# A change to a kernel

A Trainium2 kernel in Tile for eight cores. Each change is traced through the code before it is run; then its result is given, and at the end why.

## The inputs

From the reference program:

~~~python
D_MODEL = 1024
BATCH = 1
SEQ = 512
DEPTH = 1
RET_HEADS = 4
RET_V_DIM = D_MODEL // 2 // RET_HEADS
RET_QK_DIM = RET_V_DIM // 2
RET_CHUNK = 128
ATT_HEAD_DIM = 64
ATT_HEADS = D_MODEL // 2 // ATT_HEAD_DIM
DILATED_CONFIGS = ((128, 1), (512, 4), (2048, 16))
N_EXPERTS = 16
EC_CAPACITY_FACTOR = 2
D_FF_EXPERT = 2048
RET_QK_W = RET_HEADS * RET_QK_DIM
RET_V_W = RET_HEADS * RET_V_DIM
ATT_W = ATT_HEADS * ATT_HEAD_DIM
MIX_WIDTH = RET_V_W + ATT_W
IN_PROJ_WIDTH = 2 * RET_QK_W + 2 * RET_V_W + 3 * ATT_W
RMS_EPS = 1e-6
GN_EPS = 1e-5
MASK_VALUE = -1e30
kernel_name = "hybrid_retention_dilated_attn_ec_moe"
_drawn_inputs = setup_float32
def setup_float32(seed: int = 0) -> dict:
    key = jax.random.key(0)
    ks = jax.random.split(key, 20)
    f32 = jnp.float32
    D, F, E = D_MODEL, D_FF_EXPERT, N_EXPERTS
    nrm = lambda k, shape, s: jax.random.normal(k, shape, f32) * s
    base_logit = jnp.log(2.0 ** (5.0 + jnp.arange(RET_HEADS, dtype=f32)) - 1.0)
    return {
        "x": nrm(ks[0], (BATCH, SEQ, D), 1.0),
        "c": nrm(ks[1], (BATCH, D), 1.0),
        "w_ada": nrm(ks[2], (DEPTH, D, 6 * D), 0.5 * D ** -0.5),
        "b_ada": nrm(ks[3], (DEPTH, 6 * D), 0.01),
        "g_pre_mix": 1.0 + nrm(ks[4], (DEPTH, D), 0.01),
        "g_post_mix": 1.0 + nrm(ks[5], (DEPTH, D), 0.01),
        "g_pre_ffn": 1.0 + nrm(ks[6], (DEPTH, D), 0.01),
        "g_post_ffn": 1.0 + nrm(ks[7], (DEPTH, D), 0.01),
        "w_in": nrm(ks[8], (DEPTH, D, IN_PROJ_WIDTH), D ** -0.5),
        "ret_decay_fwd": base_logit[None] + nrm(ks[9], (DEPTH, RET_HEADS), 0.1),
        "ret_decay_bwd": base_logit[None] + nrm(ks[10], (DEPTH, RET_HEADS), 0.1),
        "w_out": nrm(ks[11], (DEPTH, MIX_WIDTH, D), MIX_WIDTH ** -0.5),
        "w_router": nrm(ks[12], (DEPTH, D, E), D ** -0.5),
        "w_gate_e": nrm(ks[13], (DEPTH, E, D, F), D ** -0.5),
        "w_up_e": nrm(ks[14], (DEPTH, E, D, F), D ** -0.5),
        "w_down_e": nrm(ks[15], (DEPTH, E, F, D), F ** -0.5),
    }
def setup_float32(seed=0):
    import zlib
    import numpy as np
    out = dict(_drawn_inputs(seed))
    spreads = {}
    factors = {'g_pre_mix': 4.082, 'g_post_mix': 3.37, 'g_post_ffn': 8.0}
    for name, (base, spread) in spreads.items():
        noise = np.random.default_rng([zlib.crc32(name.encode()), seed]).standard_normal(out[name].shape)
        drawn = base * np.exp(spread * noise) if base else spread * noise
        out[name] = __import__('jax').numpy.asarray(drawn.astype(out[name].dtype))
    for name, factor in factors.items():
        out[name] = (out[name] * factor).astype(out[name].dtype)
    return out
def setup_inputs():
    return {k: jnp.asarray(v).astype(jnp.bfloat16) for k, v in setup_float32(0).items()}
~~~

## The kernel

This version passes the check below.

~~~python
import math
import concourse.bass as bass
from concourse import mybir
BF = mybir.dt.bfloat16
F32 = mybir.dt.float32
I32 = mybir.dt.int32
A = mybir.AluOpType
AF = mybir.ActivationFunctionType
AX = mybir.AxisListType
KB = 1024
NW = 7
CHUNKS = ((0, 512), (512, 256), (768, 256))
DEPTH = 4
def input_shard_spec():
    m = ("core_a", "core_b", "hbm")
    return {
        "w_ada": (None, None, m),
        "b_ada": (None, m),
        "w_gate_e": (None, m, None, None),
        "w_up_e": (None, m, None, None),
        "w_down_e": (None, m, None, None),
    }
def kernel(tc, ins, outs):
    nc = tc.nc
    out = outs[0]
    G = [list(range(8))]
    pid_sp = nc.sync.partition_id()
    pid_v = nc.vector.partition_id()
    nsync = mybir.DependencyInfo(mybir.DependencyClass.Sync, mybir.DependencyReason.DATA)
    with (
        tc.sbuf_pool(name="big", bufs=1) as big,
        tc.sbuf_pool(name="per", bufs=1) as per,
        tc.psum_pool(name="ps", bufs=8) as pp,
    ):
        def at(off, shape, dt, name):
            return big.tile(shape, dt, name=name, offset=off)
        def psum(name, dt=F32, n=512):
            return pp.tile([128, n], dt, name=name, tag="ps")
        G0, U0, G1, U1, D = 0, 32 * KB, 64 * KB, 96 * KB, 128 * KB
        o = U1
        vecs = at(o, [128, 128], BF, "vecs"); o += 256
        vecT = at(o, [128, 32], F32, "vecT"); o += 128
        cbT = at(o, [128, 14], F32, "cbT"); o += 64
        cvec = at(o, [14, 128], BF, "cvec"); o += 256
        csl = at(o, [128, 8, 2], BF, "csl"); o += 32
        cf = at(o, [128, 4, 8], F32, "cf"); o += 128
        wada = [at(o + 4096 * i, [128, 8, 256], BF, f"wada{i}") for i in range(3)]
        sbs = [at(o + 2 * KB * i, [128, 512], F32, f"sbs{i}") for i in range(4)]
        rbs = [at(o + 8 * KB + 2 * KB * i, [128, 512], F32, f"rbs{i}") for i in range(2)]; o += 12 * KB
        rbs += [at(o + 8 * KB + 2 * KB * i, [128, 512], F32, f"rbs{2 + i}") for i in range(2)]
        xh = [at(o + 4 * KB * i, [128, 2, 1024], BF, f"x{i}") for i in range(2)]
        vf = at(o, [128, 4, 192], F32, "vf")
        vh = at(o + 3 * KB, [128, 4, 128], BF, "vh")
        vl = at(o + 4 * KB, [128, 4, 128], BF, "vl")
        sg = at(o + 5 * KB, [128, 4, 64], F32, "sg")
        bvb = at(o + 6 * KB, [128, 192], F32, "bvb")
        brow = at(o + 6912, [2, 192], F32, "brow"); o += 8 * KB
        win = at(o, [128, 8, NW * 64], BF, "win"); o += 7 * KB
        dS = at(o, [128, 7, 128], F32, "dS"); o += 3584
        onf = at(o, [128, 128], F32, "onf"); o += 512
        assert o <= 128 * KB
        o = G1
        whq = [[at(o + 2 * KB * i + 256 * k, [128, 128], BF, f"whq{i}{k}") for k in range(8)] for i in range(2)]
        wlq = [[at(o + 4 * KB + 2 * KB * i + 256 * k, [128, 128], BF, f"wlq{i}{k}") for k in range(8)] for i in range(2)]
        o += 8 * KB
        whv = [at(o + 384 * k, [128, 192], BF, f"whv{k}") for k in range(8)]; o += 3 * KB
        wlv = [at(o + 384 * k, [128, 192], BF, f"wlv{k}") for k in range(8)]; o += 3 * KB
        xTp = [at(o + 2048 * k, [128, 2, 512], BF, f"xT{k}") for k in range(4)]; o += 8 * KB
        sqs = [at(o + 2 * KB + 2 * KB * i, [128, 1024], BF, f"sqs{i}") for i in range(2)]
        rbc = at(o, [128, 512], F32, "rbc"); o += 2 * KB
        assert o <= 96 * KB
        o = D
        wout = at(o, [128, 8, 1024], BF, "wout"); o += 16 * KB
        qk = [at(o + 2 * KB * i, [128, 512], F32, f"qk{i}") for i in range(2)]
        rth = [at(o + KB * i, [128, 512], BF, f"rth{i}") for i in range(4)]; o += 4 * KB
        qkh = [at(o + KB * i, [128, 512], BF, f"qkh{i}") for i in range(2)]; o += 2 * KB
        qkl = [at(o + KB * i, [128, 512], BF, f"qkl{i}") for i in range(2)]; o += 2 * KB
        ry1 = at(o, [128, 4, 128], F32, "ry1"); o += 2 * KB
        ry2 = at(o, [128, 4, 64], F32, "ry2"); o += KB
        yr1 = at(o, [64, 8, 128], F32, "yr1"); o += 4 * KB
        yr2 = at(o, [64, 8, 64], F32, "yr2"); o += 2 * KB
        oh = o
        pth = [at(o + KB * i, [128, 4, 128], BF, f"pth{i}") for i in range(2)]; o += 2 * KB
        ptl = [at(o + KB * i, [128, 4, 128], BF, f"ptl{i}") for i in range(2)]; o += 2 * KB
        rtl = [at(o + KB * i, [128, 512], BF, f"rtl{i}") for i in range(4)]; o += 4 * KB
        h2a = at(oh, [128, 4, 1024], BF, "h2a")
        ob = o
        bstr = at(o, [128, 7, 128], F32, "bstr"); o += 3584
        dstr = at(o, [128, 7, 128], F32, "dstr"); o += 3584
        orow_ = o
        grow = [at(o + 2 * KB * i, [128, 512], F32, f"grow{i}") for i in range(3)]
        yn = at(o + 6 * KB, [64, 8, 64], F32, "yn")
        xrow = at(o + 8 * KB, [128, 512], BF, "xrow")
        xoT = at(o + 9 * KB, [128, 8, 64], BF, "xoT")
        yTh = at(o + 10 * KB, [128, 8, 64], BF, "yTh")
        yTl = at(o + 11 * KB, [128, 8, 64], BF, "yTl")
        wx = at(o + 12 * KB, [128, 8, 16], F32, "wx")
        wxl = at(o + 12 * KB + 512, [128, 2, 8, 16], BF, "wxl")
        prm = at(o + 13 * KB, [128, 128], F32, "prm")
        wr = at(o + 13 * KB + 512, [128, 8, 16], BF, "wr")
        slot = at(o + 13 * KB + 768, [128, 64], F32, "slot")
        assert o + 14 * KB <= 192 * KB
        tmp1 = at(oh, [128, 7, 128], F32, "tmp1")
        tmp2 = at(oh + 3584, [128, 7, 128], F32, "tmp2")
        dst = at(o, [128, 7, 128], F32, "dst_a")
        dst2 = at(o + 3584, [128, 7, 128], F32, "dst_b")
        dI = at(o + 10 * KB, [128, 128], I32, "dI")
        m01 = at(o + 10 * KB + 512, [128, 256], F32, "m01")
        mg = at(D + 16 * KB, [128, 512], F32, "mg")
        mgT = at(D + 18 * KB, [128, 8, 64], F32, "mgT")
        junk = at(D + 20 * KB, [128, 512], BF, "junk")
        h2r = at(D + 21 * KB, [128, 512], BF, "h2r")
        h2t = at(D + 22 * KB, [128, 512], F32, "h2t")
        thr = at(ob, [128, 7, 128], F32, "thr")
        scr = at(ob + 4 * KB, [128, 512], BF, "scr")
        sel = at(ob + 5 * KB, [128, 4, 2, 64], BF, "sel")
        idb = per.tile([128, 128], BF, name="idb")
        idf = per.tile([128, 128], F32, name="idf")
        moda = per.tile([128, 48], F32, name="moda")
        affa = per.tile([128, 4, 16], F32, name="affa")
        x1f = per.tile([128, 512], F32, name="x1f")
        gvf = per.tile([128, 512], F32, name="gvf")
        selT = per.tile([128, 4, 128], BF, name="selT")
        xeT = per.tile([128, 8, 2, 64], BF, name="xeT")
        hT = per.tile([128, 16, 128], BF, name="hT")
        gat = per.tile([128, 4], F32, name="gat")
        gcol = per.tile([128, 1], F32, name="gcol")
        def warm(n):
            pw = psum("warm")
            for _ in range(n):
                nc.tensor.matmul(pw[:, 0:128], idb[:], idb[:], start=True, stop=True)
        dz = per.tile([128, 2], BF, name="dz")
        nc.sync.dma_start(out=cvec[0:8, :], in_=ins["c"][0].rearrange("(k p) -> k p", p=128))
        nc.sync.dma_start(out=cvec[8:14, :], in_=ins["b_ada"][0].rearrange("(k p) -> k p", p=128))
        nc.scalar.preload_act_table_set("natural_log_exp_and_others")
        wa_src = ins["w_ada"][0].rearrange("(k p) n -> p k n", p=128)
        for i in range(3):
            nc.sync.dma_start(out=wada[i][:], in_=wa_src[:, :, 256 * i:256 * i + 256])
        hr = pid_sp // 2
        for i, nm in enumerate(("ret_decay_fwd", "ret_decay_bwd")):
            nc.sync.dma_start(out=dz[:, i:i + 1], in_=ins[nm][0:1, bass.ds(hr, 1)].to_broadcast([128, 1]))
        x_src = ins["x"][0].rearrange("(p t) d -> p t d", t=4)
        for i in range(2):
            nc.sync.dma_start(out=xh[i][:], in_=x_src[:, 2 * i:2 * i + 2, :])
        for i, nm in enumerate(("g_pre_mix", "g_post_mix", "g_pre_ffn", "g_post_ffn")):
            nc.sync.dma_start(out=vecs[8 * i:8 * i + 8, :], in_=ins[nm][0].rearrange("(k p) -> k p", p=128))
        wi_src = ins["w_in"][0].rearrange("(k p) n -> p k n", p=128)
        offs = (1536 + 64 * pid_sp, 64 * hr, 2048 + 64 * pid_sp, 256 + 64 * hr, 2560 + 64 * pid_sp, 512 + 64 * pid_sp,
                1024 + 64 * pid_sp)
        win_dma = [nc.sync.dma_start(out=win[:, :, 64 * j:64 * j + 64], in_=wi_src[:, :, bass.ds(of, 64)])
                   for j, of in enumerate(offs)]
        wq = []
        def wload(dst, src):
            ins_ = nc.sync.dma_start(out=dst, in_=src)
            if len(wq) >= DEPTH:
                tc.add_manual_dep(ins_.ins, wq[-DEPTH].ins.name, nsync, reason="bounded prefetch depth")
            wq.append(ins_)
        wg = {}
        def load_gu(which, fh, base):
            for k in range(8):
                for e in range(2):
                    src = ins["w_up_e" if which else "w_gate_e"][0, e].rearrange("(k p) f -> p k f", p=128)
                    t = at(base + 2 * KB * (2 * k + e), [128, 1024], BF, f"w{e}{which}{k}{fh}")
                    wload(t[:], src[:, k, 1024 * fh:1024 * fh + 1024])
                    wg[e, which, k, fh] = t
        for dh in range(2):
            nc.sync.dma_start(out=xrow[64 * dh:64 * dh + 64, :],
                              in_=ins["x"][0, bass.ds(pid_sp * 64, 64), 512 * dh:512 * dh + 512])
        load_gu(0, 0, G0)
        nc.sync.dma_start(out=wout[:], in_=ins["w_out"][0].rearrange("(k p) n -> p k n", p=128))
        nc.sync.dma_start(out=wr[:], in_=ins["w_router"][0].rearrange("(k p) n -> p k n", p=128))
        load_gu(1, 0, U0)
        ET = mybir.EngineType
        ms = tc.manual_schedule(engines={ET.PE, ET.Activation, ET.DVE, ET.Pool})
        ms.__enter__()
        with tc.collective(replica_groups=G, shared_outs=[moda[:], yr1[:], yr2[:]], sems=3) as cc:
            eps = per.tile([128, 2], F32, name="eps")
            slt = per.tile([128, 8], F32, name="slt")
            nslope = per.tile([128, 1], F32, name="nslope")
            zf = per.tile([128, 6], F32, name="zf")
            ss = per.tile([128, 4], F32, name="ss")
            rst = per.tile([128, 4], F32, name="rst")
            f2 = lambda t_: t_.rearrange("p a b -> p (a b)")
            def rsqrt(dst_, src, b_):
                nc.scalar.activation(dst_, src, AF.Ln, bias=b_)
                nc.scalar.activation(dst_, dst_, AF.Exp, scale=-0.5)
            nc.gpsimd.memset(onf[:], 1.0)
            nc.gpsimd.affine_select(out=idf[:], in_=onf[:], pattern=[[-1, 128]], base=0, channel_multiplier=1,
                                    compare_op=A.is_equal, fill=0.0)
            nc.gpsimd.iota(dS[:], pattern=[[1, 7], [4, 128]], base=-3, channel_multiplier=-4,
                           allow_small_or_imprecise_dtypes=True)
            nc.gpsimd.iota(dI[:], pattern=[[1, 128]], base=512, channel_multiplier=-1)
            for i in range(8):
                nc.gpsimd.memset(slt[:, i:i + 1], -(2.0 ** -(i + 1)))
            nc.gpsimd.memset(eps[:, 0:1], 1e-6)
            nc.gpsimd.memset(eps[:, 1:2], 1e-5)
            nc.gpsimd.iota(slot[:], pattern=[[1, 64]], base=0, channel_multiplier=0, allow_small_or_imprecise_dtypes=True)
            nc.vector.tensor_copy(idb[:], idf[:])
            pcv = psum("pcv", BF, 1024)
            nc.tensor.transpose(pcv[:, 0:14], cvec[:], idb[0:14, 0:14])
            cT = cbT[:, 0:8]
            nc.vector.tensor_copy(cbT[:], pcv[:, 0:14])
            nc.scalar.activation(cf[:, 0, :], cT, AF.Exp, scale=-1.0)
            nc.scalar.activation(tmp1[:], dS[:], AF.Abs)
            nc.vector.tensor_scalar(cf[:, 0, :], cf[:, 0, :], 1.0, None, A.add)
            nc.vector.reciprocal(cf[:, 1, :], cf[:, 0, :])
            nc.vector.tensor_tensor(cf[:, 2, :], cT, cf[:, 1, :], A.mult)
            nc.vector.tensor_copy(csl[:, :, 0], cf[:, 2, :])
            nc.vector.tensor_tensor(csl[:, :, 1], cf[:, 2, :], csl[:, :, 0], A.subtract)
            nc.vector.tensor_tensor(prm[:, 0:64], idf[:, 0:64], idf[:, 64:128], A.add)
            nc.vector.tensor_copy(prm[:, 64:128], prm[:, 0:64])
            m0 = m01[:, 0:128]
            m1 = m01[:, 128:256]
            ad3 = tmp1[:, 3, :]
            nc.vector.tensor_scalar(tmp2[:], tmp1[:], 64.0, -1e30, A.is_gt, A.mult)
            nc.vector.tensor_single_scalar(dI[:], dI[:], 3, A.bitwise_and)
            nc.vector.tensor_scalar(m0, dI[:], 0.0, None, A.is_equal)
            nc.vector.scalar_tensor_tensor(m0, ad3, 256.0, m0, A.is_le, A.add)
            nc.vector.scalar_tensor_tensor(m0, ad3, 64.0, m0, A.is_le, A.add)
            nc.vector.tensor_scalar(m1, m0, 2.0, math.log(2.0), A.is_ge, A.mult)
            nc.vector.tensor_scalar(tmp2[:, 3, :], m0, 0.0, -1e30, A.is_equal, A.mult)
            nc.vector.tensor_tensor(tmp2[:, 3, :], tmp2[:, 3, :], m1, A.add)
            nc.vector.tensor_scalar(m1, m0, 3.0, math.log(1.5), A.is_ge, A.mult)
            nc.vector.tensor_tensor(tmp2[:, 3, :], tmp2[:, 3, :], m1, A.add)
            pm = psum("pm")
            for ct in range(6):
                for k in range(8):
                    nc.tensor.matmul(pm[:, 2 * ct:2 * ct + 2], wada[ct // 2][:, k, 128 * (ct % 2):128 * (ct % 2) + 128],
                                     csl[:, k, :], start=k == 0, stop=k == 7)
                if ct % 2:
                    warm((13, 13, 10)[ct // 2])
            modm = per.tile([128, 6], F32, name="modm")
            pmv = pm[:, 0:12].rearrange("p (c h) -> p c h", h=2)
            nc.vector.tensor_tensor(modm[:], pmv[:, :, 0], cbT[:, 8:14], A.add)
            mod_ready = nc.vector.tensor_tensor(modm[:], pmv[:, :, 1], modm[:], A.add)
            for d_ in win_dma[3:]:
                tc.add_manual_dep(d_.ins, mod_ready.ins.name, nsync, reason="the modulation's all-gather goes first")
            inc = cc.remote_dma_broadcast_einops(moda[:].rearrange("p (r c) -> p r c", r=8), modm[:],
                                                 remote_sem=cc.sems[0], repeat="R p c -> S p R c")
            cc.wait_inc(cc.sems[0], inc, acquire=[moda[:]])
            z, zn, lg, nlg = zf[:, 0:2], zf[:, 2:4], zf[:, 0:2], zf[:, 4:6]
            nc.vector.tensor_copy(z, dz[:])
            nc.scalar.activation(zn, z, AF.Abs)
            nc.scalar.activation(zn, zn, AF.Exp, scale=-1.0)
            nc.scalar.activation(zn, zn, AF.Ln, bias=1.0)
            nc.vector.scalar_tensor_tensor(lg, z, 0.0, zn, A.min, A.subtract)
            nc.vector.tensor_scalar(nlg, lg, -1.0, None, A.mult)
            nc.vector.tensor_scalar(dst[:], dS[:], 0.0, lg[:, 0:1], A.max, A.mult)
            nc.vector.tensor_scalar(dst2[:], dS[:], 0.0, nlg[:, 1:2], A.min, A.mult)
            nc.vector.tensor_tensor(dst[:], dst[:], dst2[:], A.add)
            xT = [xTp[k // 2][:, k % 2, :] for k in range(8)]
            px = [psum(f"px{i}", BF, 1024) for i in range(4)]
            def x_flip(hx):
                for k in range(8):
                    for t in range(2):
                        c0 = 512 * (k % 2) + 256 * hx + 128 * t
                        nc.tensor.transpose(px[k // 2][:, c0:c0 + 128], xh[hx][:, t, 128 * k:128 * k + 128], idb[:])
            def xsq(t):
                nc.scalar.activation(sqs[t % 2][:], xh[t // 2][:, t % 2, :], AF.Square, scale=1.0 / 32,
                                     accum_out=ss[:, t:t + 1])
            x_flip(0)
            pv = psum("pv", BF, 1024)
            nc.tensor.transpose(pv[:, 0:32], vecs[0:32, :], idb[0:32, 0:32])
            nc.vector.tensor_copy(vecT[:], pv[:, 0:32])
            gpm, gqm, gpf, gqf = (vecT[:, 8 * i:8 * i + 8] for i in range(4))
            x_flip(1)
            xsq(0)
            xsq(1)
            nc.vector.tensor_copy(f2(xTp[0][:]), px[0][:])
            nc.scalar.copy(f2(xTp[1][:]), px[1][:])
            sec = [moda[:, 8 * i:8 * i + 8] for i in range(6)]
            shm, scm, gam, shf, scf, gaf = sec
            sv = per.tile([128, 4, 8], F32, name="sv")
            gv1, s2, shf_, gv2 = (sv[:, i, :] for i in range(4))
            s1 = per.tile([128, 8], F32, name="s1")
            nc.vector.scalar_tensor_tensor(s1[:], scm, 1.0, gpm, A.add, A.mult)
            shb = per.tile([128, 8, 2], BF, name="shb")
            nc.vector.tensor_copy(shb[:, :, 0], shm)
            nc.vector.tensor_tensor(shb[:, :, 1], shm, shb[:, :, 0], A.subtract)
            nc.vector.tensor_copy(f2(xTp[2][:]), px[2][:])
            nc.vector.tensor_copy(f2(xTp[3][:]), px[3][:])
            for wh_, wl_, a, b in ((whq[0], wlq[0], 0, 128), (whq[1], wlq[1], 128, 256), (whv, wlv, 256, 448)):
                for k in range(8):
                    nc.scalar.activation(wh_[k][:], win[:, k, a:b], AF.Identity, scale=s1[:, k:k + 1])
                    nc.vector.scalar_tensor_tensor(wl_[k][:], win[:, k, a:b], s1[:, k:k + 1], wh_[k][:], A.mult,
                                                   A.subtract)
                if a == 128:
                    xsq(2)
                    xsq(3)
                    rsqrt(rst[:], ss[:], eps[:, 0:1])
            nc.gpsimd.tensor_tensor(gv1, gam, gqm, A.mult)
            nc.gpsimd.tensor_scalar(s2, scf, 1.0, None, A.add)
            nc.gpsimd.tensor_tensor(s2, s2, gpf, A.mult)
            nc.gpsimd.tensor_copy(shf_, shf)
            nc.gpsimd.tensor_tensor(gv2, gaf, gqf, A.mult)
            svb = per.tile([128, 2, 32], BF, name="svb")
            svf = sv[:].rearrange("p a b -> p (a b)")
            nc.gpsimd.tensor_copy(svb[:, 0, :], svf)
            nc.gpsimd.tensor_tensor(svb[:, 1, :], svf, svb[:, 0, :], A.subtract)
            b16 = lambda v: v.unsqueeze(2).to_broadcast([128, 8, 16])
            nc.gpsimd.tensor_tensor(wx[:], wr[:], b16(s2), A.mult)
            nc.gpsimd.tensor_copy(wxl[:, 0], wx[:])
            nc.gpsimd.tensor_tensor(wxl[:, 1], wx[:], wxl[:, 0], A.subtract)
            pa = [psum("pa"), psum("pb")]
            pb = psum("pbias")
            pbv = psum("pbv")
            for i in range(2):
                for w in (whq[i], wlq[i]):
                    for k in range(8):
                        nc.tensor.matmul(pa[i][:], w[k][:], xT[k], start=k == 0 and w is whq[i], stop=k == 7 and w is wlq[i])
            for i in range(2):
                for k in range(8):
                    nc.tensor.matmul(pb[:, 2 * i:2 * i + 2], win[:, k, 128 * i:128 * i + 128], shb[:, k, :],
                                     start=k == 0, stop=k == 7)
            pr = psum("pr")
            for t in range(4):
                nc.tensor.matmul(pr[:, 128 * t:128 * t + 128], rst[:, t:t + 1].to_broadcast([128, 128]), idf[:],
                                 start=True, stop=True)
            nc.scalar.copy(rbc[:], pr[:])
            for k in range(8):
                nc.tensor.matmul(pbv[0:2, 0:192], shb[:, k, :], win[:, k, 256:448], start=k == 0, stop=k == 7)
            nc.scalar.copy(brow[:], pbv[0:2, 0:192])
            nc.scalar.activation(dstr[:], dst[:], AF.Exp)
            nc.vector.tensor_copy(nslope[:], slt[:, bass.ds(pid_v, 1)])
            nc.vector.scalar_tensor_tensor(bstr[:], tmp1[:], nslope[:], tmp2[:], A.mult, A.add)
            bc = per.tile([128, 4], F32, name="bc")
            bqk = bc[:, 2:4]
            nc.vector.tensor_copy(bc[:, 0:2], pb[:, 0:4].rearrange("p (i h) -> p i h", h=2)[:, :, 1])
            nc.vector.tensor_tensor(bqk, pb[:, 0:4].rearrange("p (i h) -> p i h", h=2)[:, :, 0], bc[:, 0:2], A.add)
            nc.vector.tensor_scalar(bqk[:, 0:1], bqk[:, 0:1], 0.125, None, A.mult)
            for i in range(2):
                nc.vector.scalar_tensor_tensor(qk[i][:], pa[i][:], 0.125 if i == 0 else 1.0, rbc[:], A.mult, A.mult)
                nc.scalar.activation(qkh[i][:], qk[i][:], AF.Identity, bias=bqk[:, i:i + 1])
            for i in range(2):
                nc.vector.scalar_tensor_tensor(qkl[i][:], qk[i][:], bqk[:, i:i + 1], qkh[i][:], A.add, A.subtract)
            for t in range(4):
                pvv = psum("pvv")
                for k in range(8):
                    for w in (whv, wlv):
                        nc.tensor.matmul(pvv[:, 0:192], xT[k][:, 128 * t:128 * t + 128], w[k][:],
                                         start=k == 0 and w is whv, stop=k == 7 and w is wlv)
                if t == 0:
                    pbb = psum("pbb")
                    nc.tensor.matmul(pbb[:, 0:192], onf[0:2, :], brow[:], start=True, stop=True)
                    nc.scalar.copy(bvb[:], pbb[:, 0:192])
                nc.vector.scalar_tensor_tensor(vf[:, t, :], pvv[:, 0:192], rst[:, t:t + 1], bvb[:], A.mult, A.add)
            nc.scalar.copy(vh[:], vf[:, :, 0:128])
            nc.gpsimd.tensor_tensor(vl[:], vf[:, :, 0:128], vh[:], A.subtract)
            nc.scalar.activation(sg[:], vf[:, :, 128:192], AF.Exp, scale=-1.0)
            nc.scalar.activation(sg[:], sg[:], AF.Ln, bias=1.0)
            nc.scalar.activation(sg[:], sg[:], AF.Exp, scale=-1.0)
            def three(ps_, l0, l1, r0, r1, first=True):
                nc.tensor.matmul(ps_, l0, r0, start=first, stop=False)
                nc.tensor.matmul(ps_, l1, r0, start=False, stop=False)
                nc.tensor.matmul(ps_, l0, r1, start=False, stop=True)
            def mkrow(i_, dst_):
                pg = psum("pg")
                for i in range(4):
                    for hl in range(2):
                        for h in range(2):
                            c_ = 8 * i_ + 4 * h + i
                            nc.tensor.matmul(pg[64 * h:64 * h + 64, 128 * i:128 * i + 128],
                                             svb[:, hl, c_:c_ + 1].to_broadcast([128, 64]), idb[:],
                                             start=hl == 0, stop=hl == 1)
                nc.scalar.copy(dst_, pg[:])
            am = per.tile([128, 4, 4], F32, name="am")
            for t in range(4):
                c0, c1 = 128 * t, 128 * t + 128
                prt = psum("prt")
                three(prt[:], qkh[1][64:128, c0:c1], qkl[1][64:128, c0:c1], qkh[0][64:128, :], qkl[0][64:128, :])
                dstrip = f2(dstr[:, 3 - t:7 - t, :])
                rb = rbs[t]
                nc.vector.tensor_tensor(rb[:], prt[:], dstrip, A.mult)
                nc.scalar.copy(rth[t][:], rb[:])
                nc.gpsimd.tensor_tensor(rtl[t][:], rb[:], rth[t][:], A.subtract)
            nc.gpsimd.tensor_tensor(ry1[:, :, 64:128], vf[:, :, 128:192], sg[:], A.mult)
            pscs = []
            for t in range(4):
                c0, c1 = 128 * t, 128 * t + 128
                psc = psum("psc")
                three(psc[:], qkh[0][0:64, c0:c1], qkl[0][0:64, c0:c1], qkh[1][0:64, :], qkl[1][0:64, :])
                pscs.append(psc)
            def att_s(t):
                nc.vector.tensor_tensor(sbs[t][:], pscs[t][:], f2(bstr[:, 3 - t:7 - t, :]), A.add)
                nc.vector.tensor_reduce(am[:, t, 0:1], sbs[t][:], axis=AX.X, op=A.max, negate=True)
            def expo(t):
                nc.scalar.activation(sbs[t][:], sbs[t][:], AF.Exp, bias=am[:, t, 0:1], accum_out=am[:, t, 1:2])
            def flip(t):
                ppt = psum("ppt")
                for j in range(4):
                    nc.tensor.transpose(ppt[:, 128 * j:128 * j + 128], sbs[t][:, 128 * j:128 * j + 128], idf[:])
                phf, plf = f2(pth[t % 2][:]), f2(ptl[t % 2][:])
                nc.scalar.copy(phf, ppt[:])
                nc.vector.tensor_tensor(plf, ppt[:], phf, A.subtract)
            def att_v(t):
                ph, pl = pth[t % 2], ptl[t % 2]
                py = psum("py")
                n = 0
                for l_, r_ in ((ph, vh), (ph, vl), (pl, vh)):
                    for j in range(4):
                        nc.tensor.matmul(py[:, 0:64], l_[:, j, :], r_[:, j, 0:64], start=n == 0, stop=n == 11)
                        n += 1
                return py
            def att_y(t, py):
                nc.vector.reciprocal(am[:, t, 2:3], am[:, t, 1:2])
                nc.vector.tensor_scalar(ry2[:, t, :], py[:, 0:64], am[:, t, 2:3], None, A.mult)
            att_s(0)
            expo(0)
            att_s(1)
            expo(1)
            att_s(2)
            expo(2)
            flip(0)
            att_s(3)
            flip(1)
            expo(3)
            pyr = psum("pyr")
            for t in range(4):
                n = 0
                for l_, r_ in ((rth, vh), (rth, vl), (rtl, vh)):
                    for j in range(4):
                        nc.tensor.matmul(pyr[:, 64 * t:64 * t + 64], l_[j][:, 128 * t:128 * t + 128], r_[:, j, 64:128],
                                         start=n == 0, stop=n == 11)
                        n += 1
            nc.scalar.copy(ry1[:, :, 0:64], pyr[:, 0:256].rearrange("p (t c) -> p t c", t=4))
            inc = cc.remote_dma_broadcast_einops(yr1[:], ry1[:], remote_sem=cc.sems[1],
                                                 rearrange="R (S a) t c -> S (a t) R c", sizes={"S": 8})
            cc.wait_inc(cc.sems[1], inc, acquire=[yr1[:]])
            py0 = att_v(0)
            flip(2)
            att_y(0, py0)
            py1 = att_v(1)
            flip(3)
            att_y(1, py1)
            py2 = att_v(2)
            py3 = att_v(3)
            att_y(2, py2)
            att_y(3, py3)
            pxo = [psum("pxo0", BF, 1024), psum("pxo1", BF, 1024)]
            for i in range(4):
                for dh in range(2):
                    hs = slice(64 * dh, 64 * dh + 64)
                    nc.tensor.transpose(pxo[dh][:, 64 * i:64 * i + 64], xrow[hs, 128 * i:128 * i + 128], idb[hs, hs])
            for dh in range(2):
                nc.scalar.copy(f2(xoT[:, 4 * dh:4 * dh + 4, :]), pxo[dh][:, 0:256])
            plx = psum("plx")
            for h in range(2):
                for k in range(8):
                    nc.tensor.matmul(plx[0:64, 0:16], xoT[:, k, :], wxl[:, h, k, :], start=k + h == 0, stop=k + h == 8)
            for h in range(2):
                for k in range(8):
                    nc.tensor.matmul(plx[0:64, 16:32], svb[:, h, 16 + k:17 + k].to_broadcast([128, 64]), wr[:, k, :],
                                     start=k + h == 0, stop=k + h == 8)
            lx = per.tile([64, 32], F32, name="lx")
            xss = per.tile([128, 2], F32, name="xss")
            nc.scalar.activation(junk[:], xrow[:], AF.Square, scale=1.0 / 32, accum_out=xss[:, 0:1])
            pxs = psum("pxs")
            nc.tensor.matmul(pxs[:, 0:1], prm[:], xss[:, 0:1], start=True, stop=True)
            mkrow(0, grow[0][:])
            inc = cc.remote_dma_broadcast_einops(yr2[:], ry2[:], remote_sem=cc.sems[2],
                                                 rearrange="R (S a) t c -> S (a t) R c", sizes={"S": 8})
            cc.wait_inc(cc.sems[2], inc, acquire=[yr2[:]])
            bs = per.tile([64, 4, 2, 6], F32, name="bs")
            mv = per.tile([64, 4, 2], F32, name="mv")
            gr = per.tile([64, 4], F32, name="gr")
            for h in range(4):
                for i in range(2):
                    nc.vector.bn_stats(bs[:, h, i, :], yr1[:, 2 * h + i, 0:64])
                nc.vector.bn_aggr(mv[:, h, :], bs[:, h, :, :])
            rsqrt(gr[:], mv[:, :, 1], eps[0:64, 1:2])
            for h in range(4):
                nc.vector.scalar_tensor_tensor(yn[:, 2 * h:2 * h + 2, :], yr1[:, 2 * h:2 * h + 2, 0:64], mv[:, h, 0:1],
                                               yr1[:, 2 * h:2 * h + 2, 64:128], A.subtract, A.mult)
            nc.vector.tensor_tensor(yn[:].rearrange("p (h i) c -> p h (i c)", i=2),
                                    yn[:].rearrange("p (h i) c -> p h (i c)", i=2),
                                    gr[:].unsqueeze(2).to_broadcast([64, 4, 128]), A.mult)
            nc.scalar.copy(lx[:], plx[0:64, 0:32])
            nc.scalar.copy(xss[:, 1:2], pxs[:, 0:1])
            mkrow(1, grow[1][:])
            mkrow(2, grow[2][:])
            mkrow(3, gvf[:])
            pmx = [psum("pmx0"), psum("pmx1")]
            for hf, src_ in ((0, f2(yn[:])), (1, f2(yr2[:]))):
                pty = psum("pty")
                for j in range(4):
                    nc.tensor.transpose(pty[:, 64 * j:64 * j + 64], src_[:, 128 * j:128 * j + 128], idf[0:64, 0:64])
                th = f2(yTh[:, 4 * hf:4 * hf + 4, :])
                nc.scalar.copy(th, pty[:, 0:256])
                nc.vector.tensor_tensor(f2(yTl[:, 4 * hf:4 * hf + 4, :]), pty[:, 0:256], th, A.subtract)
                for r_ in (yTh, yTl):
                    for k in range(4 * hf, 4 * hf + 4):
                        for q in range(2):
                            for dh in range(2):
                                nc.tensor.matmul(pmx[q][64 * dh:64 * dh + 64, 0:256], r_[:, k, :],
                                                 wout[:, k, 512 * dh + 256 * q:512 * dh + 256 * q + 256],
                                                 start=k == 0 and r_ is yTh, stop=k == 7 and r_ is yTl)
            nc.gpsimd.iota(thr[:], pattern=[[1, 7], [4, 128]], base=-3, channel_multiplier=-4,
                           allow_small_or_imprecise_dtypes=True)
            nc.gpsimd.tensor_scalar(thr[:], thr[:], 0.0, -1e-38, A.is_lt, A.mult)
        with tc.collective(replica_groups=G, shared_outs=[affa[:], h2a[:]], sems=3) as cc:
            st = per.tile([128, 8], F32, name="st")
            r1, r2 = st[:, 4:5], st[:, 5:6]
            c2 = [slice(256 * q, 256 * q + 256) for q in range(2)]
            gsq = lambda src, q, col: nc.scalar.activation(junk[:, c2[q]], src, AF.Square, scale=1.0 / 32,
                                                           accum_out=st[:, col:col + 1])
            nc.vector.tensor_tensor(mg[:, c2[0]], pmx[0][:, 0:256], grow[0][:, c2[0]], A.mult)
            gsq(pmx[1][:, 0:256], 1, 1)
            nc.vector.tensor_tensor(mg[:, c2[1]], pmx[1][:, 0:256], grow[0][:, c2[1]], A.mult)
            gsq(pmx[0][:, 0:256], 0, 0)
            nc.scalar.activation(junk[:], mg[:], AF.Square, scale=1.0 / 32, accum_out=st[:, 2:3])
            nc.vector.scalar_tensor_tensor(h2t[:], mg[:], 2.0 / 1024, xrow[:], A.mult, A.mult, accum_out=st[:, 6:7])
            pmt = [psum("pmt0"), psum("pmt1")]
            pq = psum("pq")
            pq2 = psum("pq2")
            for i in range(4):
                for dh in range(2):
                    hs = slice(64 * dh, 64 * dh + 64)
                    nc.tensor.transpose(pmt[dh][:, 64 * i:64 * i + 64], mg[hs, 128 * i:128 * i + 128], idf[hs, hs])
            for q in range(2):
                nc.tensor.matmul(pq[:, 0:1], prm[:], st[:, q:q + 1], start=q == 0, stop=q == 1)
            nc.tensor.matmul(pq2[:, 0:1], prm[:], st[:, 2:3], start=True, stop=True)
            nc.tensor.matmul(pq2[:, 1:2], prm[:], st[:, 6:7], start=True, stop=True)
            rsqrt(r1, pq[:, 0:1], eps[:, 0:1])
            ab = per.tile([128, 4], F32, name="ab")
            nc.gpsimd.tensor_scalar(x1f[:], mg[:], r1, None, A.mult)
            nc.gpsimd.tensor_tensor(x1f[:], x1f[:], xrow[:], A.add)
            for dh in range(2):
                nc.vector.tensor_copy(f2(mgT[:, 4 * dh:4 * dh + 4, :]), pmt[dh][:, 0:256])
            nc.vector.tensor_copy(ab[:, 0:2], pq2[:, 0:2])
            nc.vector.scalar_tensor_tensor(ab[:, 2:3], ab[:, 0:1], r1, ab[:, 1:2], A.mult, A.add)
            nc.vector.scalar_tensor_tensor(ab[:, 3:4], ab[:, 2:3], r1, xss[:, 1:2], A.mult, A.add)
            rsqrt(r2, ab[:, 3:4], eps[:, 0:1])
            pl_ = psum("plg")
            for k in range(8):
                nc.tensor.matmul(pl_[0:64, 0:16], mgT[:, k, :], wx[:, k, :], start=k == 0, stop=k == 7)
            warm(42)
            ra = per.tile([64, 16], F32, name="ra")
            rm = per.tile([64, 4], F32, name="rm")
            nc.vector.scalar_tensor_tensor(ra[:], pl_[0:64, 0:16], st[0:64, 4:5], lx[:, 0:16], A.mult, A.add)
            nc.vector.scalar_tensor_tensor(ra[:], ra[:], st[0:64, 5:6], lx[:, 16:32], A.mult, A.add)
            nc.vector.tensor_reduce(rm[:, 0:1], ra[:], axis=AX.X, op=A.max, negate=True)
            nc.scalar.activation(ra[:], ra[:], AF.Exp, bias=rm[:, 0:1], accum_out=rm[:, 1:2])
            nc.scalar.preload_act_table(AF.Silu)
            nc.vector.reciprocal(rm[:, 2:3], rm[:, 1:2])
            nc.vector.tensor_scalar(ra[:], ra[:], rm[:, 2:3], None, A.mult)
            inc = cc.remote_dma_broadcast_einops(affa[:], ra[:], remote_sem=cc.sems[0],
                                                 repeat="R (a t) e -> S (R a) t e", sizes={"t": 4})
            cc.wait_inc(cc.sems[0], inc, acquire=[affa[:]])
            nc.vector.scalar_tensor_tensor(h2t[:], x1f[:], r2, grow[1][:], A.mult, A.mult)
            nc.vector.tensor_tensor(h2r[:], h2t[:], grow[2][:], A.add)
            for dh in range(2):
                h2d = h2a[:, :, 512 * dh:512 * dh + 512]
                inc = cc.remote_dma_broadcast_einops(h2d, h2r[64 * dh:64 * dh + 64, :], remote_sem=cc.sems[1 + dh],
                                                     repeat="R (a t) d -> S (R a) t d", sizes={"t": 4})
                cc.wait_inc(cc.sems[1 + dh], inc, acquire=[h2d])
            af2 = per.tile([128, 4, 2], F32, name="af2")
            nc.vector.tensor_copy(af2[:], affa[:, :, bass.ds(pid_v * 2, 2)])
            rk = per.tile([128, 4, 2], F32, name="rk")
            afb = per.tile([128, 4, 4], BF, name="afb")
            pab = [psum("pab0"), psum("pab1")]
            for e in range(2):
                for t in range(4):
                    nc.tensor.matmul(pab[e][:, 128 * t:128 * t + 128], af2[:, t, e:e + 1].to_broadcast([128, 128]), idf[:],
                                     start=True, stop=True)
            pxe = [psum("pxe0"), psum("pxe1")]
            for e in range(2):
                for t in range(4):
                    nc.vector.scalar_tensor_tensor(scr[:], pab[e][:], af2[:, t, e:e + 1], f2(thr[:, 3 - t:7 - t, :]),
                                                   A.subtract, A.is_gt, accum_out=rk[:, t, e:e + 1])
                    eng = nc.vector if (t, e) == (3, 1) else nc.gpsimd
                    eng.tensor_scalar(sel[:, t, e, :], slot[:], rk[:, t, e:e + 1], None, A.is_equal)
                    for d in range(8):
                        nc.tensor.matmul(pxe[e][:, 64 * d:64 * d + 64], h2a[:, t, 128 * d:128 * d + 128], sel[:, t, e, :],
                                         start=t == 0 and d == 0, stop=t == 3 and d == 7)
                xe_in = pxe[e][:].rearrange("p (d s) -> p d s", d=8)
                (nc.vector.tensor_copy if e else nc.scalar.copy)(xeT[:, :, e, :], xe_in)
            nc.vector.tensor_copy(afb[:, :, 0:2], af2[:])
            nc.vector.tensor_tensor(afb[:, :, 2:4], af2[:], afb[:, :, 0:2], A.subtract)
        def selection_rest():
            pst = psum("pst", BF, 1024)
            pga = psum("pga")
            for t in range(4):
                sl_ = f2(sel[:, t, :, :])
                nc.tensor.matmul(pga[:, 0:4], sl_, afb[:, t, :], start=t == 0, stop=t == 3)
                nc.tensor.transpose(pst[:, 128 * t:128 * t + 128], sl_, idb[:])
            nc.vector.tensor_copy(f2(selT[:]), pst[:, 0:512])
            nc.vector.tensor_copy(gat[:], pga[:, 0:4])
            nc.vector.tensor_tensor(gcol[0:64, :], gat[0:64, 0:1], gat[0:64, 2:3], A.add)
            nc.vector.tensor_tensor(gcol[64:128, :], gat[64:128, 1:2], gat[64:128, 3:4], A.add)
        load_gu(0, 1, G1)
        load_gu(1, 1, U1)
        wd = {}
        o = D
        for ci, (c0, cw) in enumerate(CHUNKS):
            nk = 1024 // cw
            for kg in range(16 // nk):
                for e in range(2):
                    t = at(o, [128, nk, cw], BF, f"wd{ci}{kg}{e}"); o += 2 * KB
                    src = ins["w_down_e"][0, e].rearrange("(k p) d -> p k d", p=128)
                    wload(t[:], src[:, nk * kg:nk * kg + nk, c0:c0 + cw])
                    for i in range(nk):
                        wd[e, ci, nk * kg + i] = t[:, i, :]
        assert o <= 192 * KB
        sls = [per.tile([128, 512], BF, name=f"sil{i}") for i in range(2)]
        def gate_up(fc):
            pgu = [psum("pgt"), psum("pup")]
            for which in range(2):
                for k in range(8):
                    for e in range(2):
                        nc.tensor.matmul(pgu[which][64 * e:64 * e + 64, :], xeT[:, k, e, :],
                                         wg[e, which, k, fc // 2][:, 512 * (fc % 2):512 * (fc % 2) + 512],
                                         start=k == 0, stop=k == 7)
            nc.scalar.activation(sls[fc % 2][:], pgu[0][:], AF.Silu)
            nc.vector.tensor_tensor(sls[fc % 2][:], sls[fc % 2][:], pgu[1][:], A.mult)
        def flip_h(fc):
            pht = psum("pht", BF, 1024)
            for i in range(4):
                nc.tensor.transpose(pht[:, 128 * i:128 * i + 128], sls[fc % 2][:, 128 * i:128 * i + 128], idb[:])
            nc.vector.tensor_copy(hT[:, 4 * fc:4 * fc + 4, :].rearrange("p a b -> p (a b)"), pht[:, 0:512])
        gate_up(0)
        selection_rest()
        for fc in range(1, 4):
            gate_up(fc)
            flip_h(fc - 1)
        flip_h(3)
        nc.scalar.preload_act_table_set("natural_log_exp_and_others")
        o = G0
        ye = at(o, [128, 1024], BF, "ye"); o += 2 * KB
        ye2 = at(o, [128, 512], BF, "ye2"); o += KB
        par = [at(o + 4 * 2 * c0, [128, 4, cw], BF, f"par{ci}") for ci, (c0, cw) in enumerate(CHUNKS)]; o += 8 * KB
        moe = at(o, [128, 8, 512], BF, "moe"); o += 8 * KB
        oall = at(o, [128, 8, 512], BF, "oall"); o += 8 * KB
        m2 = at(o, [128, 512], F32, "m2"); o += 2 * KB
        orow = at(o, [128, 512], BF, "orow"); o += KB
        prm = at(o, [128, 128], F32, "prm2"); o += 512
        nc.vector.tensor_tensor(prm[:, 0:64], idf[:, 0:64], idf[:, 64:128], A.add)
        nc.vector.tensor_copy(prm[:, 64:128], prm[:, 0:64])
        with tc.collective(replica_groups=G, shared_outs=[moe[:], oall[:]], sems=4) as cc:
            ssq = per.tile([128, 4], F32, name="ssq")
            nc.vector.memset(ssq[:], 0.0)
            pds, moes = {}, {}
            def down(ci):
                c0, cw = CHUNKS[ci]
                pd = psum("pd")
                for k in range(16):
                    for e in range(2):
                        nc.tensor.matmul(pd[64 * e:64 * e + 64, 0:cw], hT[:, k, 64 * e:64 * e + 64], wd[e, ci, k],
                                         start=k == 0, stop=k == 15)
                nc.scalar.activation(ye[:, c0:c0 + cw], pd[:, 0:cw], AF.Identity, scale=gcol[:])
            def combine(ci):
                c0, cw = CHUNKS[ci]
                for t in range(4):
                    pc = psum("pc")
                    nc.tensor.matmul(pc[:, 0:cw], selT[:, t, :], ye[:, c0:c0 + cw], start=True, stop=True)
                    (nc.scalar.copy if t % 2 else nc.vector.tensor_copy)(par[ci][:, t, :], pc[:, 0:cw])
                hp = slice(0, 64) if ci == 0 else slice(64, 128)
                hc = slice(0, 512) if ci == 0 else slice(256 * (ci - 1), 256 * ci)
                inc = cc.remote_dma_broadcast_einops(moe[hp, :, hc], par[ci][:], remote_sem=cc.sems[ci],
                                                     rearrange="R (S a) t c -> S (a t) R c", sizes={"S": 8})
                cc.wait_inc(cc.sems[ci], inc, acquire=[moe[hp, :, hc]])
            def reduce(ci):
                cw = CHUNKS[ci][1]
                hp = slice(0, 64) if ci == 0 else slice(64, 128)
                hc = slice(0, 512) if ci == 0 else slice(256 * (ci - 1), 256 * ci)
                pr_ = psum("pr_")
                for r in range(8):
                    nc.tensor.matmul(pr_[hp, 0:cw], idb[hp, hp], moe[hp, r, hc], start=r == 0, stop=r == 7)
                nc.scalar.activation(ye2[hp, hc], pr_[hp, 0:cw], AF.Square, scale=1.0 / 32, accum_out=ssq[hp, ci:ci + 1])
                nc.vector.tensor_tensor(m2[hp, hc], pr_[hp, 0:cw], gvf[hp, hc], A.mult)
            down(0)
            down(1)
            combine(0)
            down(2)
            combine(1)
            reduce(0)
            combine(2)
            reduce(1)
            reduce(2)
            nc.vector.tensor_reduce(ssq[:, 3:4], ssq[:, 0:3], axis=AX.X, op=A.add)
            pf = psum("pf")
            nc.tensor.matmul(pf[:, 0:1], prm[:], ssq[:, 3:4], start=True, stop=True)
            fr = per.tile([128, 2], F32, name="fr")
            rsqrt(fr[:, 1:2], pf[:, 0:1], eps[:, 0:1])
            nc.vector.scalar_tensor_tensor(orow[:], m2[:], fr[:, 1:2], x1f[:], A.mult, A.add)
            inc = cc.remote_dma_broadcast_einops(oall[:], orow[:], remote_sem=cc.sems[3], repeat="R p c -> S p R c")
            cc.wait_inc(cc.sems[3], inc, acquire=[oall[:]])
        ms.__exit__(None, None, None)
        for dh in range(2):
            eng = nc.sync if dh == 0 else nc.scalar
            eng.dma_start(out=out[0].rearrange("(r l) d -> l r d", l=64)[:, :, 512 * dh:512 * dh + 512],
                          in_=oall[64 * dh:64 * dh + 64, :, :])
~~~

## The check

Each version is built for the chip and then run in the instruction-level simulator with its race detector on. The run must end, and the outputs must be finite and agree with the reference within bounds. A version can fail by a data race, a semaphore race, a deadlock, NaN or inf, wrong values, a read of memory that it has not written, or a refusal by the build. The simulator fills memory that was never written with NaN and refuses most reads of bytes that still belong to an earlier tile. Tile gives a tile its slot at its first write; tiles of one tag take their slots in the order in which the code first writes them, while other ready work may be reordered; a deadlock over slots is found when the kernel is built.

## Change 1, to the kernel above

~~~diff
--- before.py
+++ after.py
@@ -1,6 +1,8 @@
 import math
 import concourse.bass as bass
 from concourse import mybir
+from concourse.libnrt import PhysicalAddress
+from concourse.kernels.custom_comms.subchip_allgather import get_dma_mask_from_physical, logical_to_physical_core_id
 BF = mybir.dt.bfloat16
 F32 = mybir.dt.float32
 I32 = mybir.dt.int32
@@ -672,8 +674,8 @@
             combine(0)
             down(2)
             combine(1)
+            combine(2)
             reduce(0)
-            combine(2)
             reduce(1)
             reduce(2)
             nc.vector.tensor_reduce(ssq[:, 3:4], ssq[:, 0:3], axis=AX.X, op=A.add)
@@ -682,8 +684,15 @@
             fr = per.tile([128, 2], F32, name="fr")
             rsqrt(fr[:, 1:2], pf[:, 0:1], eps[:, 0:1])
             nc.vector.scalar_tensor_tensor(orow[:], m2[:], fr[:, 1:2], x1f[:], A.mult, A.add)
-            inc = cc.remote_dma_broadcast_einops(oall[:], orow[:], remote_sem=cc.sems[3], repeat="R p c -> S p R c")
-            cc.wait_inc(cc.sems[3], inc, acquire=[oall[:]])
+            for arm in tc.SwitchCoreId([ET.Pool]):
+                rank = arm.logical % 8
+                phys = [logical_to_physical_core_id(arm.logical - rank + r, arm.node_id_4, trn_type="TRN2") for r in range(8)]
+                pa = PhysicalAddress.from_phys(phys[0], node_id=arm.node_id_4)
+                masks = [get_dma_mask_from_physical(p_, phys[0]) for p_ in phys]
+                cc.remote_dma(oall[:, rank, :], orow[:], remote_sem=cc.sems[3], pid=pa.pnc, routing_id=pa.rid,
+                              dma_engine_mask=masks[rank])
+                if rank == 0:
+                    cc.wait_inc(cc.sems[3], sum(bin(m_).count("1") for m_ in masks), acquire=[oall[:]])
         ms.__exit__(None, None, None)
         for dh in range(2):
             eng = nc.sync if dh == 0 else nc.scalar
~~~

### Trace

1. The diff, in order.
 - Two imports are added: `PhysicalAddress`, and the helpers `get_dma_mask_from_physical` and `logical_to_physical_core_id`.
 - `combine(2)` moves in front of `reduce(0)`. It touches tag `ps`, `par[2]`, `moe[64:128, :, 256:512]` and `cc.sems[2]`.
 - The closing all-to-all broadcast of `orow` into `oall` is replaced by a per-core switch on Pool. Each arm sends one `remote_dma` into `oall[:, rank, :]` on one destination core, counted on `cc.sems[3]`. Only the arm with `rank == 0` holds a `wait_inc` that acquires `oall`.
 - The last loop, which stores `oall` to `out`, is unchanged.

2. The imports only supply build-time numbers. `ET` is bound earlier by `ET = mybir.EngineType`, and its binding is still live at the switch. The bodies of the helpers are not printed, so their values are not guessed at.

3. Is slot order still sound with `combine(2)` first? The old `ps` order was: down(0) 1, down(1) 1, combine(0) 4, down(2) 1, combine(1) 4, reduce(0) 1, combine(2) 4, reduce(1) 1, reduce(2) 1, pf 1. The new order puts four `pc` tiles before the `pr_` of reduce(0).
 - There are eight slots of one bank each. Every `pc` is written by one matmul and emptied by one copy on ScalarE or VectorE, and neither copy needs a later `ps` tile.
 - The `pd` of down(2) is emptied by the activation into `ye[:, 768:1024]`, which is issued before combine(2) in either order.
 - No tile waits for one that is written after it, so no slot cycle forms.

4. Do the combine(2) bytes collide with reduce(0)?
 - `par[2]` starts 8*768 = 6144 bytes into the `par` region and takes 4*256*2 = 2048 bytes, ending at 8192, which is exactly the region. `par[1]` ends at 6144.
 - The arrivals of combine(2) land in partitions 64..127, columns 256..511. reduce(0) reads partitions 0..63 and reduce(1) reads partitions 64..127, columns 0..255. These are disjoint.
 - Each chunk has its own semaphore, `cc.sems[0]` to `cc.sems[2]`, so the move mixes no counts.
 - reduce(2) still comes after the acquire on `cc.sems[2]`. This hunk alters order only.

5. Is the new send legal and ordered after its source? `orow[:]` is bf16 `[128, 512]`, and the VectorE `scalar_tensor_tensor` writes it in full before the switch. `oall[:, rank, :]` is also bf16 `[128, 512]`. Both are in SBUF, and the issuing engine is Pool, which may issue a DMA. Tile sees the read of `orow` by name, so the send follows that write. `orow` is not rewritten later.

6. Does the count on core 0 add up? Suppose rank 0, 3 and 7 as trips.
 - Rank 0 sends into slice 0 with `masks[0]`, rank 3 into slice 3 with `masks[3]`, and rank 7 into slice 7 with `masks[7]`. All name `phys[0]` through `pa.pnc` and `pa.rid`.
 - The expected total is the sum of the set bits over the eight masks, which matches one increment per engine in a mask. The Trainium skill states that each participating engine's last descriptor is a strongly ordered +1 that lands after that engine's data.
 - The total can be met only when every engine of every sender has posted. The eight slices do not overlap. How `remote_dma` lowers a partial mask is not printed.
 - On core 0, then, `oall` is complete after the wait.

7. May a sender reach core 0 before its `oall` bytes are free? `oall` starts at G0 + 2 KB + 1 KB + 8 KB + 8 KB = 19 KB, over the gate weights loaded by `load_gu(0, 0, G0)`. It is still listed in `shared_outs=[moe[:], oall[:]]`, as in the old collective. In addition, each sender's `orow` needs `pr_` from all three chunks, whose sums take data from all eight cores, core 0 included. Core 0 sends its chunks after its own `down`, which needs `hT`, which in turn needs every `gate_up`. So core 0 has finished reading its gate weights before any sender has an `orow`.

8. What writes `oall` on a core whose rank is not 0? Take rank 3.
 - Its own send targets `phys[0]`, not itself. No other core targets it either, because every arm uses `phys[0]`.
 - The old `repeat="R p c -> S p R c"` delivered eight slices to every core S. That delivery is removed together with its wait, and no memset or local copy replaces it.
 - Thus on ranks 1..7 all eight slices of `oall`, 8*512*2 = 8192 bytes per partition, receive no write at all.

9. Does anything read `oall` there? The closing loop stands outside the switch: `eng.dma_start(out=out[0].rearrange(...)..., in_=oall[64 * dh:64 * dh + 64, :, :])`, with `dh` 0 on Sync and 1 on the scalar queue. No rank guards it.
 - On rank 3 it reads partitions 0..63 and then 64..127 across all eight slices.
 - The last writes to those addresses were the DMAs of the gate weights, under names `w{e}0{k}0`: byte 19 KB falls inside the tile at 18 KB, which is `w100040`-like in position (k = 4, e = 1), and the range runs to 27 KB.
 - These bytes belong to other tiles, and `oall` itself was never filled. The simulator refuses such a read.

10. A correction to step 9: the tile at 18 KB has index 9 = 2*4 + 1, so its name is `w1040`. The finding does not change.

11. Could the reading be harmless because only core 0's output matters? Nothing printed restricts which core's `out` is examined, and that harness line is not shown. The read itself still occurs on seven cores whatever is compared afterwards. If the declaration in `shared_outs` counted as a write, stale weights or NaN would go into those cores' `out`.

12. Weighing. The moved `combine(2)` and the arrival count on core 0 close. The missing delivery on ranks 1..7 is certain on every schedule, and it is met at the first closing store. The forecast is a refused read of `oall` bytes that no one has written under that name. The remaining doubt is whether declaring `oall` in `shared_outs` lets the read through and only core 0's output is compared.

Verdict before the run: it reads memory that it has not written, or goes out of bounds (chance of passing: 23 in 100).

### Result

The version read memory that it had not written, or went out of bounds.

~~~text
concourse.bass_interp.WorkerFailure: Worker process crashed during simulation: 2 (exit code 1), 3 (exit code 1), 4 (exit code 1), 5 (exit code 1), 6 (exit code 1), 7 (exit code 1), 8 (exit code 1)
Worker 2 raised RuntimeError: Attempt to read data for sbuf tensor oall_1722 (id: 283) accessed memory that's potentially conflicting with
- w1040_296 (line 38, id: 163)
- w0050_298 (line 38, id: 164)
- w1050_300 (line 38, 
~~~

## Why change 1 failed

Another version passed the same check. Against the failing version:

~~~diff
--- before.py
+++ after.py
@@ -637,6 +637,7 @@
         prm = at(o, [128, 128], F32, "prm2"); o += 512
         nc.vector.tensor_tensor(prm[:, 0:64], idf[:, 0:64], idf[:, 64:128], A.add)
         nc.vector.tensor_copy(prm[:, 64:128], prm[:, 0:64])
+        nc.gpsimd.memset(f2(oall[:]).bitcast(F32), 0.0)
         with tc.collective(replica_groups=G, shared_outs=[moe[:], oall[:]], sems=4) as cc:
             ssq = per.tile([128, 4], F32, name="ssq")
             nc.vector.memset(ssq[:], 0.0)
~~~

The old closing broadcast, `repeat="R p c -> S p R c"`, pushed every core's `orow` into every core's `oall`. Change 1 sends each `orow` only to `phys[0]`, so on seven of the eight cores nothing writes `oall`. The closing loop `in_=oall[64 * dh:64 * dh + 64, :, :]` stands outside the switch and runs on every core.

`oall` starts at G0 + 19 KB and ends at 27 KB. The first tile named, `w1040`, covers 18 to 20 KB, `w0050` 20 to 22 KB and `w1050` 22 to 24 KB. Those bytes still belong to the gate weights, so the read is refused. Workers 2 to 8 crash and worker 1 is not listed, which fits seven cores without arrivals. `shared_outs` did not count as a local write. The deciding rule, that bytes of an earlier tile may not be read, comes from the stated check and the message.

The added `nc.gpsimd.memset(f2(oall[:]).bitcast(F32), 0.0)` gives every core a local write. It removes the refusal but delivers no result: seven cores would then store zeros to `out`. So it silences the check there. A chip would raise no such error; it would store stale bytes on those seven cores. Whether anyone reads their `out` is not printed.

The trace in hindsight. The forecast was right. Steps 8 and 9 decided it: no arrival for ranks 1 to 7, yet an unguarded read. The result settles the doubt of steps 11 and 12: listing `oall` in `shared_outs` does not let the read through. The passing version suggests, without proving, that only core 0's output is compared. Step 9's "`w100040`-like" is false; `w1040` is right, as step 10 says and the message confirms. The offsets, 8192 bytes and the 2*4 + 1 index recount correctly. Step 6 left the lowering of a partial mask open, since it is not printed; core 0's worker is not among those that crashed.

To carry over. When an all-to-all delivery becomes a gather to one core, check every later read of the destination on the other cores, above all one placed after the per-core switch without a rank guard.
